# A change to a kernel

A Trainium2 kernel in raw Bass. Each change is traced through the code before it is run; then its result is given, and at the end why.

## The inputs

From the reference program:

~~~python
D_MODEL = 1024
BATCH = 1
SEQ = 256
DEPTH = 2
GRID_W = 64
Q_BLOCK = 128
HEAD_DIM = 64
ROPE_THETA = 10000.0
EPS = 1e-6
NEG_INF = -1e30
A_HEADS = 8
A_KV_HEADS = 2
B_HEADS = 8
B_BRANCHES = ((128, 1), (512, 4), (2048, 16))
NUM_BUCKETS = 32
REL_MAX_DISTANCE = 1024
C_HEADS = 16
C_Q_RANK = 256
C_KV_RANK = 128
C_NOPE_DIM = 64
C_ROPE_DIM = 32
C_V_DIM = 64
D_FF = 4 * D_MODEL
A_Q_W = A_HEADS * HEAD_DIM
A_KV_W = A_KV_HEADS * HEAD_DIM
B_W = B_HEADS * HEAD_DIM
AB_IN_W = A_Q_W + 2 * A_KV_W + 3 * B_W
AB_OUT_IN = A_Q_W + B_W
C_DOWN_W = C_Q_RANK + C_KV_RANK + C_ROPE_DIM
C_QK_DIM = C_NOPE_DIM + C_ROPE_DIM
C_OUT_IN = C_HEADS * C_V_DIM
N_EVEN = (DEPTH + 1) // 2
N_ODD = DEPTH // 2
N_MIXERS = 4
RMS_EPS = 1e-6
D_FF_2 = ((8 * D_MODEL // 3 + 255) // 256) * 256
DA_HEAD_DIM = 64
DA_HEADS = D_MODEL // (2 * DA_HEAD_DIM)
DA_QBLOCK = 128
RT_HEADS = 4
RT_KEY_DIM = D_MODEL // RT_HEADS
RT_VAL_DIM = 2 * RT_KEY_DIM
RT_CHUNK = 128
SG_WIDTH = 3 * D_MODEL
SG_GROUPS = 8
def setup_inputs(seed=0):
    out = dict(first_inputs(seed))
    for name, value in second_inputs(seed + 1).items():
        if name != "x":
            out[name + "_2"] = value
    return out
def setup_inputs(seed=0):
    import zlib
    import numpy as np
    out = dict(_drawn_inputs(seed))
    spreads = {}
    factors = {'norm_mix_g': 4.603,
     'a_q_norm_g': 8.0,
     'a_k_norm_g': 8.0,
     'c_q_norm_g': 8.0,
     'c_kv_norm_g': 4.633,
     'ffn1_norm_2': 3.913,
     'ffn2_norm_2': 5.488,
     'da_q_gain_2': 7.313,
     'da_k_gain_2': 7.709,
     'da_subln_2': 10.739,
     'rt_subln_2': 58.045}
    for name, (base, spread) in spreads.items():
        noise = np.random.default_rng([zlib.crc32(name.encode()), seed]).standard_normal(out[name].shape)
        drawn = base * np.exp(spread * noise) if base else spread * noise
        out[name] = __import__('jax').numpy.asarray(drawn.astype(out[name].dtype))
    for name, factor in factors.items():
        out[name] = (out[name] * factor).astype(out[name].dtype)
    return out
~~~

## The kernel

This version passes the check below. Parts that the changes do not touch are left out, as marked.

~~~python
from contextlib import ExitStack
import math
import numpy as np
import concourse.bass as bass
from concourse import mybir
F32 = mybir.dt.float32
F32R = mybir.dt.float32r
BF16 = mybir.dt.bfloat16
ALU = mybir.AluOpType
ACT = mybir.ActivationFunctionType
AX_X = mybir.AxisListType.X
P = 128
T = 256
TB = T // P
D = 1024
KC = D // P
# ... lines 17 to 22 left out
WARM = 12
FINAL_Q = 4
HD = 64
A_HEADS, B_HEADS, C_HEADS, DA_HEADS, RT_HEADS = 8, 8, 16, 8, 4
C_NOPE, C_ROPE, C_RANK = 64, 32, 256
C_QK = C_NOPE + C_ROPE
RT_DV = 512
D_FF = 4096
D_FF2 = 2816
NB = 32
BRANCHES = ((128, 1), (512, 4), (2048, 16))
LAM_INIT = 0.8 - 0.6 * math.exp(0.0)
REL = 512
WIN = 384
MLP_G = D_FF // IN_W
SWI_G = D_FF2 // IN_W
# ... lines 39 to 44 left out
FIRST = {}
_n = 0
for _name, _count in STAGES:
    FIRST[_name] = _n
# ... lines 49 to 56 left out
C_ID, C_ONES, C_BLK, C_ROTA, C_ROTC, C_FLIP = (k * P for k in range(6))
# ... lines 58 to 64 left out
def after(static, i, step):
    return static if i is None else i * step + static
def program(nc, weights, x, gains, columns, consts, rel_bias, lam, scratch, out):
    with ExitStack() as ctx:
        def sb(name, shape, dt=F32):
            return ctx.enter_context(nc.sbuf_tensor(name, shape, dt))
        def sem(name):
            return ctx.enter_context(nc.semaphore(name))
# ... lines 73 to 76 left out
        xn = sb("xn", [P, TB * D])
        xh = sb("xh", [P, KC, T], F32R)
        xl = sb("xl", [P, KC, T], F32R)
        hid = sb("hid", [P, 3, 2 * T])
        hidh = sb("hidh", [P, 3, 2, T], F32R)
# ... lines 82 to 84 left out
        mats = sb("mats", [P, 5 * P])
# ... lines 86 to 88 left out
        eps = sb("eps", [P, 1])
        ssq = sb("ssq", [P, 3])
        table_sb = sb("table_sb", [P, 1])
        std8 = sb("std8", [P, 2, 8])
        rstd8 = sb("rstd8", [P, 2, 8])
# ... lines 94 to 101 left out
        ls = sb("ls", [P, 8])
        ident, ones, blk, rota, rotc = (mats[:, k * P:(k + 1) * P] for k in range(5))
# ... lines 104 to 107 left out
        up = [ctx.enter_context(nc.psum_tensor(f"up{k}", [P, 512], F32)) for k in range(4)]
        accs = ctx.enter_context(nc.psum_tensor("accs", [P, 4, 512], F32))
# ... lines 110 to 113 left out
        x_loaded = sem("x_loaded")
        gain_loaded = sem("gain_loaded")
        mats_loaded = sem("mats_loaded")
# ... lines 117 to 119 left out
        filled = sem("filled")
# ... lines 121 to 132 left out
        def S(name):
            if name not in SEMS:
                SEMS[name] = sem(name)
            return SEMS[name]
        def W(part, n, k, lo, hi, width=IN_W):
            return part[:, n % SPLIT, k * width + lo:k * width + hi]
        def split_high(act, m, i=None):
            act.wait_ge(raw_loaded[m % RAW], after(16 * (m // RAW + 1), i, 16))
            if m >= SPLIT:
                act.wait_ge(slab_used, after(m - SPLIT + 1, i, RAW))
            nc.scalar.copy(whi[:, m % SPLIT, :], raw[:, m % RAW, :]).then_inc(hi_ready, 1)
        def split_low(dve, m, i=None):
            dve.wait_ge(hi_ready, after(m + 1, i, RAW))
            nc.vector.tensor_tensor(wlo[:, m % SPLIT, :], raw[:, m % RAW, :],
                                    whi[:, m % SPLIT, :].bitcast(F32),
                                    ALU.subtract).then_inc(lo_ready, 1)
# ... lines 149 to 196 left out
        def stay_warm(count):
            for _ in range(count):
                nc.tensor.matmul(up[3][:, :], zero[:, 0:P], zero[:, :], start=True, stop=True)
# ... lines 200 to 222 left out
        def turn_block(pe, q, t):
            for b in (2 * t, 2 * t + 1):
                pe.wait_ge(xn_ready, 3 * q + (1 if t == 0 else b))
                for c in range(4):
                    f = t * D + (4 * (b % 2) + c) * P
                    mm = nc.tensor.transpose(up[b][:, c * P:(c + 1) * P], xn[:, f:f + P], ident)
                mm.then_inc(turned, 1)
# ... lines 230 to 234 left out
        def root_block(act, s, t):
# ... lines 236 to 238 left out
            nc.scalar.activation(std[:, t:t + 1], ssq[:, 2 * t:2 * t + 1], ACT.Sqrt,
                                 bias=half_sum[:, :] if t else eps[:, :],
                                 scale=1.0 / D).then_inc(std_ready, 1)
# ... lines 242 to 247 left out
        def norm_scalar(act, q, s, n):
            nc.scalar.activation(table_sb[:, :], eps[:, :], ACT.Sqrt)
            norms = [s - 1, s] if q == FINAL_Q else [s]
# ... lines 251 to 256 stand in the diff
                if v != norms[0]:
                    square_piece(act, v, 1)
# ... lines 259 to 262 left out
        def scale_block(dve, s, t, dst, factors, done):
            dve.wait_ge(std_ready, tick_block(s, t))
            nc.vector.reciprocal(rstd[:, t:t + 1], std[:, t:t + 1]).then_inc(rstd_ready, 1)
            dve.wait_ge(rstd_ready, tick_block(s, t))
            for block_, lo, hi in PIECES:
                if block_ == t:
                    nc.vector.scalar_tensor_tensor(dst[:, lo:hi], h[:, t, lo:hi], rstd[:, t:t + 1],
                                                   factors[:, lo:hi], ALU.mult, ALU.mult).then_inc(done, 1)
# ... lines 271 to 274 left out
        def take_low(dve, q, t):
            for b in (2 * t, 2 * t + 1):
                dve.wait_ge(xh_ready, 4 * q + b + 1)
                c = 4 * (b % 2)
                nc.vector.tensor_tensor(xl[:, c:c + 4, t * P:(t + 1) * P],
                                        up[b][:, :].rearrange("p (c n) -> p c n", c=4),
                                        xh[:, c:c + 4, t * P:(t + 1) * P].bitcast(F32),
                                        ALU.subtract).then_inc(xl_ready, 1)
        def norm_vector(dve, q, s, n, u=None, factor=1.0):
            def scales(t):
                if q == FINAL_Q:
                    dve.wait_ge(S("final_gain"), 16)
                    scale_block(dve, s - 1, t, h[:, t, :], final_gain, h_ready)
                    if t == 1:
# ... lines 289 to 297 stand in the diff
            half_bias(dve, s - (q == FINAL_Q))
            scales(1)
            take_low(dve, q, 1)
            split_low(dve, n + 1)
        def add_piece(dve, u, p, n, factor):
# ... lines 303 to 312 left out
            nc.vector.scalar_tensor_tensor(
                h[:, t, lo:hi], accs[:, 2 * t + lo // 512:2 * t + hi // 512, :].rearrange("p a n -> p (a n)"),
                factor, h[:, t, lo:hi], ALU.mult, ALU.add).then_inc(h_ready, 1)
        def sum_tokens(dst, squares, heads, first=True, last=True):
            return nc.tensor.matmul(dst, squares, heads, start=first, stop=last)
        def spread(dst, column):
            heads = column.shape[1]
            w = P // heads
            for m in range(heads):
                mm = nc.tensor.matmul(dst[m * w:(m + 1) * w, :], column[:, m:m + 1].broadcast_to([P, w]),
                                      ident, start=True, stop=True)
            return mm
# ... lines 325 to 376 left out
        def ahead(n, name, kind, left):
            count = 2 * MLP_G if kind == "mlp" else 3 * SWI_G
            return n + 2 < SLABS and n < FIRST[name] + count - left
        def feed_scalar(act, name, kind, s, i, per):
# ... lines 381 to 391 left out
            if j == (kind != "mlp"):
                act.wait_ge(S("feed_hidden"), after(FED[name] + g + 1, i, per))
                nc.scalar.copy(hidh[:, g % per, :, :].rearrange("p a n -> p (a n)"),
                               hid[:, g % per, :]).then_inc(S("feed_hidden_high"), 1)
        def feed_vector(dve, name, kind, s, i, per):
# ... lines 397 to 401 left out
            dve.wait_ge(S("feed_act"), after(FED[name] + g + 1, i, per))
# ... lines 403 to 406 left out
            else:
                dve.wait_ge(slab_used, after(n + 1, i, RAW))
                nc.vector.tensor_tensor(hid[:, g % per, :], up[2 * (g % per) + 1][:, :],
                                        hid[:, g % per, :], ALU.mult
                                        ).then_inc(S("feed_hidden"), 1)
            dve.wait_ge(S("feed_hidden_high"), after(FED[name] + g + 1, i, per))
            nc.vector.tensor_tensor(hidl[:, g % per, :, :].rearrange("p a n -> p (a n)"),
# ... lines 414 to 426 stand in the diff
                    if s >= 3:
                        if a["bias"]:
# ... lines 429 to 436 left out
            def turn(u):
                pe.wait_ge(S(nm + "_probs"), TB * (u + 1))
                if u >= 2:
                    pe.wait_ge(S(nm + "_turned_copy"), u - 1)
                for kb in range(TB):
# ... lines 442 to 454 stand in the diff
                mm.then_inc(S(nm + "_o"), 1)
            for u in range(units + 3):
                if u < units:
# ... lines 458 to 460 left out
                if u >= 3:
                    values(u - 3)
                    if a["sub"] and u % 2 == 0:
# ... lines 464 to 480 stand in the diff
                    for b in range(TB):
                        src = prob[:, slot, b * T:(b + 1) * T] if a["bias"] else sbank(s)[:, b * T:(b + 1) * T]
                        nc.scalar.activation(prob[:, slot, b * T:(b + 1) * T], src, ACT.Exp,
                                             bias=nmx[:, s % 4, b:b + 1], scale=a["scale"],
                                             accum_out=den[:, s % 4, b:b + 1]).then_inc(S(nm + "_exp"), 1)
            def turned_copy(u):
# ... lines 487 to 489 left out
                nc.scalar.copy(hid[:, u % 2, :], up[2 + u % 2][:, :]).then_inc(S(nm + "_turned_copy"), 1)
            for u in range(units + 3):
# ... lines 492 to 495 left out
                if u >= 3 and u % 2 == 0:
# ... lines 497 to 500 left out
                    else:
                        nc.scalar.copy(xh[:, a["chunk"] + c, :], accs[:, c % 2, 0:T]
                                       ).then_inc(S(nm + "_o_high"), 1)
        def sub_scalar(act, a, c):
            nm = a["name"]
# ... lines 506 to 537 stand in the diff
                        if u >= ring:
                            dve.wait_ge(S(nm + "_turned"), u - ring + 1)
                        a["bias"](u, prob[:, slot, :], sbank(s), S(nm + "_biased"))
                        dve.wait_ge(S(nm + "_biased"), s + 1)
                        src = prob[:, slot, :].rearrange("p (b n) -> p b n", b=TB)
                    nc.vector.tensor_reduce(mx[:, s % 4, :], src, AX_X, ALU.max).then_inc(S(nm + "_max"), 1)
                    dve.wait_ge(S(nm + "_max"), s + 1)
                    nc.vector.tensor_scalar(nmx[:, s % 4, :], mx[:, s % 4, :], -a["scale"], None,
                                            ALU.mult).then_inc(S(nm + "_neg_max"), 1)
            def back(u):
                s = u * nm_s
                dve.wait_ge(S(nm + "_exp"), TB * nm_s * (u + 1))
                nc.vector.reciprocal(rden[:, s % 4:s % 4 + nm_s, :], den[:, s % 4:s % 4 + nm_s, :]
                                     ).then_inc(S(nm + "_rden"), 1)
                dve.wait_ge(S(nm + "_rden"), u + 1)
# ... lines 553 to 559 stand in the diff
                                            ALU.mult).then_inc(S(nm + ("_first" if nm_s == 2 else "_probs")), 1)
                if nm_s == 2:
# ... lines 562 to 568 left out
            for u in range(units + 3):
                if u < units:
                    front(u)
                if 1 <= u <= units:
# ... lines 573 to 581 stand in the diff
                                                ALU.subtract).then_inc(S(nm + "_o_low"), 1)
        assert (MLP_G - 1) % 3 == 0
        final_gain = hid[:, 1:3, :].rearrange("p a n -> p (a n)")
        sub_rstd = sb("sub_rstd", [P, 2 * T])[:, :]
        sub_o = sb("sub_o", [P, 2 * T])[:, :]
        def head_out(u):
            return accs[64 * (u % 2):64 * (u % 2) + 64, (u // 2) % 2, 0:T]
        def area(chunk, n):
            return big[:, chunk * T:(chunk + n) * T].rearrange("p (c n) -> p c n", n=T)
        qa, ka, qb, kb_ = area(0, 4), area(4, 1), area(5, 4), area(9, 4)
# ... lines 592 to 598 stand in the diff
            for b in range(TB):
                ins = nc.vector.tensor_tensor(dst[:, b * T:(b + 1) * T], src[:, b * T:(b + 1) * T],
                                              toep[:, u, (1 - b) * P:(1 - b) * P + T], ALU.add)
            ins.then_inc(done, 1)
        def bias_da(u, dst, src, done):
# ... lines 604 to 623 stand in the diff
        qr, kr = area(0, 8), xn[:, :].rearrange("p (c n) -> p c n", n=T)
        vr = big[:, 8 * T:24 * T].rearrange("p (t n) -> p t n", t=TB)
        gr = area(24, 16)
        sq2, rs2, qn2, t2 = (xn[:, k * 512:(k + 1) * 512] for k in range(4))
# ... lines 628 to 681 left out
        def ab_scalar(act):
            for s in range(9):
# ... lines 684 to 689 left out
                if s in (1, 3, 5):
                    j, w = s // 2, width(s // 2)
                    act.wait_ge(S("ab_sum"), j + 1)
                    nc.scalar.activation(std8[:, 0, 0:w // HD], accs[:, 0, 0:w // HD], ACT.Sqrt,
                                         bias=eps[:, :], scale=1.0 / HD).then_inc(S("ab_std"), 1)
        def ab_vector(dve):
            for s in range(9):
# ... lines 697 to 711 left out
                if s in (2, 4, 6):
# ... lines 713 to 715 left out
                    for c in range(w // T):
                        nc.vector.tensor_tensor(dst[:, c, :], qn2[:, c * T:(c + 1) * T], cosA,
                                                ALU.mult).then_inc(S("ab_cos"), 1)
                    dve.wait_ge(S("ab_rot"), j + 1)
                    for c in range(w // T):
                        nc.vector.tensor_tensor(t2[:, c * T:(c + 1) * T], accs[:, 1, c * T:(c + 1) * T],
                                                sinA, ALU.mult).then_inc(S("ab_sin"), 1)
# ... lines 723 to 726 left out
                if s in AB_PLAIN:
# ... lines 728 to 732 left out
                        dst = vb[:, :, (s - 7) * IN_W:(s - 6) * IN_W]
                    nc.vector.tensor_copy(dst, up[s % 4][:, :].rearrange("p (c n) -> p c n", c=2)
# ... lines 735 to 753 stand in the diff
                for c in range(4):
                    dve.wait_ge(S("rel_flipped"), 4 * r + c + 1)
                    nc.vector.tensor_copy(toep[:, 4 * r + c, :], up[c][:, 0:WIN]).then_inc(S("rel_taken"), 1)
        heads2 = blk[:, 0:P:HD]
        rel_sb = sb("rel_sb", [NB, B_HEADS])
        hot_sb = sub_rstd[0:NB, :]
        cnt_sb = sub_o[0:B_HEADS, :]
        tab_sb = big[0:B_HEADS, 30 * T:30 * T + REL]
        flip_sb = big[:, 32 * T:32 * T + P]
        n_c = FIRST["c_in"]
        qrot = hid[:, :, :].rearrange("p a n -> p (a n)")
        cqh, cql, ckh, ckl = hidh[:, 0, :, :], hidl[:, 0, :, :], hidh[:, 1, 0, :], hidl[:, 1, 0, :]
# ... lines 766 to 780 stand in the diff
                pe.wait_ge(lo_ready, n + 1)
                for j in range(6):
# ... lines 783 to 814 left out
        def c_scalar(act):
            split_high(act, n_c + 2)
            act.wait_ge(slab_used, n_c + 1)
            nc.scalar.activation(sq2, up[0][:, :], ACT.Square).then_inc(S("c_sq"), 1)
            split_high(act, n_c + 3)
            act.wait_ge(slab_used, n_c + 2)
            nc.scalar.copy(rs2[:, T:2 * T], up[1][:, T:2 * T]).then_inc(S("c_kr"), 1)
# ... lines 822 to 831 stand in the diff
            act.wait_ge(S("c_x"), 2)
            nc.scalar.copy(ckh, sq2[:, 0:T]).then_inc(S("c_xh"), 1)
            for w in range(14):
# ... lines 835 to 845 left out
                if w < 6 and w % 3 == 2:
                    if w == 5:
                        act.wait_ge(S("c_qmul"), 4)
                    nc.scalar.copy(qrot[:, 0:512], bank[:, :]).then_inc(S("c_taken"), 1)
# ... lines 850 to 855 left out
                else:
                    t, hf = (w - 10) // 2, (w - 10) % 2
                    nc.scalar.copy(vc[:, t, hf * 512:hf * 512 + 512], bank[:, :]).then_inc(S("c_taken"), 1)
        def c_vector(dve):
# ... lines 860 to 867 stand in the diff
                                                     ALU.mult, ALU.mult)
            ins.then_inc(S("c_x"), 1)
            dve.wait_ge(S("c_xh"), 1)
# ... lines 871 to 879 stand in the diff
            nc.vector.tensor_tensor(ckl, sq2[:, 0:T], ckh.bitcast(F32), ALU.subtract).then_inc(S("c_xl"), 1)
            dve.wait_ge(S("c_krot"), 1)
            dve.wait_ge(S("c_kr"), 1)
            nc.vector.tensor_tensor(sub_o[:, 0:T], rs2[:, T:2 * T], cosC, ALU.mult).then_inc(S("c_kmul"), 1)
            nc.vector.tensor_tensor(sub_o[:, T:2 * T], accs[:, 2, 0:T], sinC, ALU.mult).then_inc(S("c_kmul"), 1)
# ... lines 885 to 887 left out
            for s in range(2):
# ... lines 889 to 891 left out
                for c in range(2):
                    nc.vector.tensor_tensor(qrot[:, 512 + c * T:512 + (c + 1) * T], accs[:, 3, c * T:(c + 1) * T],
                                            sinC, ALU.mult).then_inc(S("c_qmul"), 1)
                    nc.vector.tensor_tensor(qrot[:, 1024 + c * T:1024 + (c + 1) * T], qrot[:, c * T:(c + 1) * T],
                                            cosC, ALU.mult).then_inc(S("c_qmul"), 1)
# ... lines 897 to 907 left out
        DA_JOB = {0: 0, 1: 1, 3: 2, 4: 3}
        def da_tensor(pe):
            def turn_of_six(i):
                for j in range(6):
# ... lines 912 to 928 left out
                    if j - 1 in DA_JOB:
                        pe.wait_ge(S("da_rstd"), after(b + 1, i, 4))
                        for m in range(4):
                            mm = spread(accs[:, b % 2, m * P:(m + 1) * P], rstd8[:, b % 2, 2 * m:2 * m + 2])
                        mm.then_inc(S("da_spread"), 1)
# ... lines 934 to 937 left out
        def da_scalar(act):
            with act.Fori(0, 2) as i:
                for j in range(6):
                    n = n_d + j
                    split_high(act, n + 2, i)
                    if j - 1 in DA_JOB:
                        b = DA_JOB[j - 1]
                        act.wait_ge(S("da_sum"), after(b + 1, i, 4))
                        nc.scalar.activation(std8[:, b % 2, :], accs[:, b % 2, 0:8], ACT.Sqrt,
                                             bias=eps[:, :], scale=1.0 / HD).then_inc(S("da_std"), 1)
                    if j in DA_JOB:
                        b = DA_JOB[j]
# ... lines 950 to 955 stand in the diff
                for j in range(6):
                    n = n_d + j
                    split_low(dve, n + 2, i)
                    if j - 1 in DA_JOB:
                        b = DA_JOB[j - 1]
# ... lines 961 to 968 stand in the diff
                        nc.vector.scalar_tensor_tensor(dst, BANKS6[j - 1], g, rs, ALU.mult, ALU.mult
                                                       ).then_inc(S("da_free"), 1)
                    if j % 3 == 2:
                        dve.wait_ge(slab_used, after(n + 1, i, RAW))
# ... lines 973 to 976 left out
                        ins.then_inc(S("da_free"), 1)
        def lambda_scalar(act):
            act.wait_ge(S("lam_sums"), 2)
            nc.scalar.activation(ls[:, 2:4], ls[:, 0:2], ACT.Exp).then_inc(S("lam_exp"), 1)
        def lambda_vector(dve):
            dve.wait_ge(lam_loaded, 16)
            for k in range(2):
                nc.vector.tensor_tensor_reduce(sub_rstd[:, k * HD:(k + 1) * HD], lamb[:, 2 * k * HD:(2 * k + 1) * HD],
                                               lamb[:, (2 * k + 1) * HD:(2 * k + 2) * HD], 1.0, 0.0,
                                               ALU.mult, ALU.add, ls[:, k:k + 1]).then_inc(S("lam_sums"), 1)
            dve.wait_ge(S("lam_exp"), 1)
            nc.vector.tensor_tensor(ls[:, 5:6], ls[:, 3:4], ls[:, 2:3], ALU.subtract).then_inc(S("lam_step"), 1)
            dve.wait_ge(S("lam_step"), 1)
            nc.vector.tensor_scalar(ls[:, 3:4], ls[:, 5:6], -LAM_INIT, None, ALU.add).then_inc(S("lam_step"), 1)
            nc.vector.tensor_scalar(ls[:, 4:5], cols[:, G_SUB:G_SUB + 1], 1.0 - LAM_INIT, None,
                                    ALU.mult).then_inc(S("lam_step"), 1)
# ... lines 993 to 1091 left out
        def ret_scalar(act):
            for u in range(RT_HEADS):
# ... lines 1094 to 1100 left out
                nc.scalar.activation(std8[:, u % 2, 0:TB], up[u % 2][:, 0:TB], ACT.Sqrt, bias=eps[:, :],
                                     scale=1.0 / RT_DV).then_inc(S("r_std"), 1)
# ... lines 1103 to 1112 left out
        def ret_vector(dve):
# ... lines 1114 to 1121 left out
            for u in range(RT_HEADS):
# ... lines 1123 to 1129 left out
                for c in range(4):
                    nc.vector.scalar_tensor_tensor(
                        sqr[c // 2][:, (c % 2) * T:(c % 2 + 1) * T], up[2 + c // 2][:, (c % 2) * T:(c % 2 + 1) * T],
                        cols[:, G_RT + 4 * u + c:G_RT + 4 * u + c + 1], hid[:, 2, T:2 * T], ALU.mult,
                        ALU.mult).then_inc(S("r_normed"), 1)
# ... lines 1135 to 1143 left out
                for c in range(2):
                    xs = slice(4 * (u % 2) + 2 * c, 4 * (u % 2) + 2 * c + 2)
                    ins = nc.vector.tensor_tensor(xl[:, xs, :].rearrange("p c n -> p (c n)"), sqr[c][:, :],
                                                  xh[:, xs, :].rearrange("p c n -> p (c n)").bitcast(F32),
                                                  ALU.subtract)
                ins.then_inc(S("r_low"), 1)
                if u + 1 < RT_HEADS:
                    split_low(dve, n_ro + 2 * u + 2)
# ... lines 1152 to 1163 stand in the diff
                split_high(act, FIRST[name] + s + 2)
        def out_vector(dve, name):
            for s in range(2):
                split_low(dve, FIRST[name] + s + 2)
# ... lines 1168 to 1174 stand in the diff
            with sp.Fori(0, turns) as i:
                for j in range(RAW):
                    sp.wait_ge(lo_ready, i * RAW + (j + 1))
                    sp.dma_start(raw[:, j, :], weights[bass.ds(i * RAW + (RAW + j), 1), :, :].rearrange(
                        "a p n -> p (a n)")).then_inc(raw_loaded[j], 16)
            for n in range((turns + 1) * RAW, SLABS):
                sp.wait_ge(lo_ready, n - RAW + 1)
                sp.dma_start(raw[:, n % RAW, :], weights[n]).then_inc(raw_loaded[n % RAW], 16)
            for t in range(TB):
                sp.wait_ge(h_ready, tick(11, 2 * t))
                sp.dma_start(out[0, t * P:(t + 1) * P, :], h[:, t, :]).then_inc(out_stored, 16)
            sp.wait_ge(out_stored, 16 * TB)
        @block.gpsimd
        def _(pool):
            nc.gpsimd.memset(zero[:, :], 0.0).then_inc(filled, 1)
            nc.gpsimd.memset(eps[:, :], EPS).then_inc(filled, 1)
            pool.dma_start(gain[:, :], gains[0:1, :].broadcast_to([P, D])).then_inc(gain_loaded, 16)
            pool.dma_start(cols[:, :], columns).then_inc(cols_loaded, 16)
            pool.dma_start(lamb[:, :], lam.broadcast_to([P, 4 * HD])).then_inc(lam_loaded, 16)
            pool.wait_ge(S("rel_sum"), 1)
# ... lines 1195 to 1204 stand in the diff
                pool.dma_start(gain[:, :], gains[s:s + 1, :].broadcast_to([P, D])).then_inc(gain_loaded, 16)
                if q == 2:
                    pool.wait_ge(S("c_krope"), 1)
                    for u in range(C_HEADS):
# ... lines 1209 to 1212 left out
                    pool.dma_start(final_gain, gains[4:5, :].broadcast_to([P, D])).then_inc(S("final_gain"), 16)
                if q == 6:
                    pool.wait_ge(S("d_biased"), 2 * DA_HEADS)
# ... lines 1216 to 1231 stand in the diff
            attend_scalar(act, att_b)
            out_scalar(act, "ab_out")
            norm_scalar(act, 1, 1, FIRST["mlp0"])
# ... lines 1235 to 1241 left out
            norm_scalar(act, FINAL_Q, 5, FIRST["swi0"])
            run_feed(act, "swi0", "swi", feed_scalar)
            norm_scalar(act, 5, 6, FIRST["da_in"])
# ... lines 1245 to 1250 stand in the diff
            norm_scalar(act, 7, 8, FIRST["swi2"])
            run_feed(act, "swi2", "swi", feed_scalar)
            norm_scalar(act, 8, 9, FIRST["rt_in"])
            rt_scalar(act)
            ret_scalar(act)
            norm_scalar(act, 9, 10, FIRST["swi3"])
# ... lines 1257 to 1265 stand in the diff
            toeplitz_vector(dve)
            attend_vector(dve, att_a)
            attend_vector(dve, att_b)
# ... lines 1269 to 1277 left out
            norm_vector(dve, FINAL_Q, 5, FIRST["swi0"], 3)
            run_feed(dve, "swi0", "swi", feed_vector)
            norm_vector(dve, 5, 6, FIRST["da_in"], 4, 0.5)
            da_vector(dve)
# ... lines 1282 to 1287 stand in the diff
            norm_vector(dve, 7, 8, FIRST["swi2"], 6, 0.5)
            run_feed(dve, "swi2", "swi", feed_vector)
            norm_vector(dve, 8, 9, FIRST["rt_in"], 7, 0.5)
            rt_vector(dve)
            ret_vector(dve)
            norm_vector(dve, 9, 10, FIRST["swi3"], 8)
            run_feed(dve, "swi3", "swi", feed_vector)
            for p in range(len(PIECES)):
# ... lines 1296 to 1305 stand in the diff
            toeplitz_tensor(pe)
            attend_tensor(pe, att_a)
            attend_tensor(pe, att_b)
# ... lines 1309 to 1314 left out
            attend_tensor(pe, att_c)
            out_tensor(pe, "c_out", ["c_o_low"], [8], 3)
            run_feed_tensor(pe, "mlp1", "mlp", 3, FINAL_Q)
            run_feed_tensor(pe, "swi0", "swi", FINAL_Q, 5)
# ... lines 1319 to 1324 stand in the diff
            rt_tensor(pe)
            ret_tensor(pe)
# ... lines 1327 to 1343 left out
def constants():
# ... lines 1345 to 1353 left out
    count = sum((np.abs(rel) <= w // (2 * d) * d) & (rel % d == 0) for w, d in BRANCHES)
# ... lines 1355 to 1451 left out
~~~

## The check

Each version is built for the chip and then run in the instruction-level simulator with its race detector on. The run must end, and the outputs must be finite and agree with the reference within bounds. A version can fail by a data race, a semaphore race, a deadlock, NaN or inf, wrong values, a read of memory that it has not written, or a refusal by the build. The simulator fills memory that was never written with NaN and refuses most reads of bytes that still belong to an earlier tile.

## Change 1, to the kernel above

~~~diff
--- before.py
+++ after.py
@@ -251,6 +251,8 @@
             for v in norms:
                 square_piece(act, v, 0)
                 root_block(act, v, 0)
+            if q == 0:
+                split_high(act, n)
             take_high(act, q, 0)
             square_piece(act, norms[0], 1)
             for v in norms:
@@ -289,9 +291,12 @@
                         half_bias(dve, s)
                 dve.wait_ge(gain_loaded, 16 * (q + 1))
                 scale_block(dve, s, t, xn[:, t * D:(t + 1) * D], gain[:, :], xn_ready)
-            split_low(dve, n)
+            if q > 0:
+                split_low(dve, n)
             add_piece(dve, u, 0, n, factor)
             scales(0)
+            if q == 0:
+                split_low(dve, n)
             add_piece(dve, u, 1, n, factor)
             take_low(dve, q, 0)
             add_piece(dve, u, 2, n, factor)
@@ -414,13 +419,13 @@
                                     hid[:, g % per, :],
                                     hidh[:, g % per, :, :].rearrange("p a n -> p (a n)").bitcast(F32),
                                     ALU.subtract).then_inc(S("feed_hidden_low"), 1)
-        prob = xn[:, :].rearrange("p (s n) -> p s n", n=TB * T)
-        PROBS = 4
+        prob4 = xn[:, :].rearrange("p (s n) -> p s n", n=TB * T)
         def sbank(s):
             return (up[0][:, :], up[1][:, :], accs[:, 3, :])[s % 3]
         def attend_tensor(pe, a):
-            nm, nm_s, units = a["name"], a["maps"], a["units"]
-            ring = PROBS // nm_s
+            nm, nm_s, units, prob = a["name"], a["maps"], a["units"], a["prob"]
+            slots = prob.shape[1]
+            ring = slots // nm_s
             def scores(u):
                 for m in range(nm_s):
                     s = u * nm_s + m
@@ -442,13 +447,13 @@
                     for b in range(TB):
                         mm = nc.tensor.transpose(
                             up[2 + u % 2][:, kb * T + b * P:kb * T + (b + 1) * P],
-                            prob[:, u * nm_s % PROBS, b * T + kb * P:b * T + (kb + 1) * P], ident)
+                            prob[:, u * nm_s % slots, b * T + kb * P:b * T + (kb + 1) * P], ident)
                 mm.then_inc(S(nm + "_turned"), 1)
             def values(u):
                 pe.wait_ge(S(nm + "_turned_copy"), u + 1)
                 c = u // 2
                 if c >= 2 and u % 2 == 0:
-                    pe.wait_ge(S(nm + "_o_low"), c - 1)
+                    pe.wait_ge(S(nm + ("_kept" if a["sub"] else "_o_low")), c - 1)
                 for kb in range(TB):
                     mm = nc.tensor.matmul(a["o"](u), a["v"](u, kb), hid[:, u % 2, kb * T:(kb + 1) * T],
                                           start=kb == 0, stop=kb == TB - 1)
@@ -464,17 +469,23 @@
                         sub_sum(pe, a, (u - 3) // 2)
         def sub_sum(pe, a, c):
             pe.wait_ge(S(a["name"] + "_sq"), c + 1)
-            if c >= 1:
-                pe.wait_ge(S(a["name"] + "_sub_std"), c)
-            nc.tensor.matmul(accs[:, 2, :], ones, hid[:, 2, :],
-                             start=True, stop=True).then_inc(S(a["name"] + "_sub_sum"), 1)
+            for m in range(4):
+                mm = sum_tokens(accs[:, 2, 4 * c + m:4 * c + m + 1], hid[:, 2, m * P:(m + 1) * P], ones[:, 0:1])
+            mm.then_inc(S(a["name"] + "_sub_sum"), 1)
+        def sub_tensor(pe):
+            pe.wait_ge(S("d_sub_rstd"), 1)
+            for c in range(4):
+                for m in range(4):
+                    mm = spread(up[c][:, m * P:(m + 1) * P], rstd16[:, 4 * c + m:4 * c + m + 1])
+                mm.then_inc(S("d_sub_spread"), 1)
         def attend_scalar(act, a):
-            nm, nm_s, units = a["name"], a["maps"], a["units"]
-            ring = PROBS // nm_s
+            nm, nm_s, units, prob = a["name"], a["maps"], a["units"], a["prob"]
+            slots = prob.shape[1]
+            ring = slots // nm_s
             def exps(u):
                 for m in range(nm_s):
                     s = u * nm_s + m
-                    slot = s % PROBS
+                    slot = s % slots
                     act.wait_ge(S(nm + "_neg_max"), s + 1)
                     if not a["bias"] and u >= ring:
                         act.wait_ge(S(nm + "_turned"), u - ring + 1)
@@ -506,32 +517,37 @@
             if c >= 1:
                 act.wait_ge(S(nm + "_sub_sum"), c)
             nc.scalar.activation(hid[:, 2, :], accs[:, c % 2, :], ACT.Square).then_inc(S(nm + "_sq"), 1)
-            act.wait_ge(S(nm + "_sub_sum"), c + 1)
-            if c >= 1:
-                act.wait_ge(S(nm + "_o_low"), c)
-            nc.scalar.activation(sub_rstd, accs[:, 2, :], ACT.Sqrt, bias=eps[:, :],
-                                 scale=1.0 / P).then_inc(S(nm + "_sub_std"), 1)
-            act.wait_ge(S(nm + "_sub_o"), c + 1)
-            nc.scalar.copy(xh[:, 2 * c:2 * c + 2, :].rearrange("p a n -> p (a n)"), sub_o
-                           ).then_inc(S(nm + "_o_high"), 1)
-        def sub_vector(dve, a, c):
-            nm = a["name"]
-            dve.wait_ge(S(nm + "_sub_std"), c + 1)
-            nc.vector.reciprocal(sub_rstd, sub_rstd).then_inc(S(nm + "_sub_rstd"), 1)
-            dve.wait_ge(S(nm + "_sub_rstd"), c + 1)
-            nc.vector.scalar_tensor_tensor(sub_o, accs[:, c % 2, :], ls[:, 4:5], sub_rstd,
-                                           ALU.mult, ALU.mult).then_inc(S(nm + "_sub_o"), 1)
-            dve.wait_ge(S(nm + "_o_high"), c + 1)
-            nc.vector.tensor_tensor(xl[:, 2 * c:2 * c + 2, :].rearrange("p a n -> p (a n)"), sub_o,
-                                    xh[:, 2 * c:2 * c + 2, :].rearrange("p a n -> p (a n)").bitcast(F32),
-                                    ALU.subtract).then_inc(S(nm + "_o_low"), 1)
+            nc.scalar.copy(kept[:, c, :], accs[:, c % 2, :]).then_inc(S(nm + "_kept"), 1)
+        std16, rstd16 = (v[:, :, :].rearrange("p a n -> p (a n)") for v in (std8, rstd8))
+        kept = prob4
+        def sub_root(act):
+            act.wait_ge(S("d_sub_sum"), 4)
+            nc.scalar.activation(std16, accs[:, 2, 0:16], ACT.Sqrt, bias=eps[:, :],
+                                 scale=1.0 / P).then_inc(S("d_sub_std"), 1)
+            for c in range(4):
+                act.wait_ge(S("d_sub_o"), c + 1)
+                nc.scalar.copy(xh[:, 2 * c:2 * c + 2, :].rearrange("p a n -> p (a n)"), kept[:, c, :]
+                               ).then_inc(S("d_o_high"), 1)
+        def sub_vector(dve):
+            dve.wait_ge(S("d_sub_std"), 1)
+            nc.vector.reciprocal(rstd16, std16).then_inc(S("d_sub_rstd"), 1)
+            dve.wait_ge(S("d_kept"), 4)
+            for c in range(4):
+                dve.wait_ge(S("d_sub_spread"), c + 1)
+                nc.vector.scalar_tensor_tensor(kept[:, c, :], kept[:, c, :], ls[:, 4:5], up[c][:, :],
+                                               ALU.mult, ALU.mult).then_inc(S("d_sub_o"), 1)
+                dve.wait_ge(S("d_o_high"), c + 1)
+                nc.vector.tensor_tensor(xl[:, 2 * c:2 * c + 2, :].rearrange("p a n -> p (a n)"), kept[:, c, :],
+                                        xh[:, 2 * c:2 * c + 2, :].rearrange("p a n -> p (a n)").bitcast(F32),
+                                        ALU.subtract).then_inc(S("d_o_low"), 1)
         def attend_vector(dve, a):
-            nm, nm_s, units = a["name"], a["maps"], a["units"]
-            ring = PROBS // nm_s
+            nm, nm_s, units, prob = a["name"], a["maps"], a["units"], a["prob"]
+            slots = prob.shape[1]
+            ring = slots // nm_s
             def front(u):
                 for m in range(nm_s):
                     s = u * nm_s + m
-                    slot = s % PROBS
+                    slot = s % slots
                     dve.wait_ge(S(nm + "_scores"), s + 1)
                     src = sbank(s).rearrange("p (b n) -> p b n", b=TB)
                     if a["bias"]:
@@ -553,7 +569,7 @@
                 if nm_s == 2:
                     nc.vector.tensor_scalar(rlam[:, u % 2, :], rden[:, s % 4 + 1, :], ls[:, 3:4], None,
                                             ALU.mult).then_inc(S(nm + "_rlam"), 1)
-                p0 = s % PROBS
+                p0 = s % slots
                 for b in range(TB):
                     pb = prob[:, p0, b * T:(b + 1) * T]
                     nc.vector.tensor_scalar(pb, pb, rden[:, s % 4, b:b + 1], None,
@@ -573,9 +589,7 @@
                     back(u - 1)
                 if u >= 3 and u % 2 == 0:
                     c = (u - 3) // 2
-                    if a["sub"]:
-                        sub_vector(dve, a, c)
-                    else:
+                    if not a["sub"]:
                         dve.wait_ge(S(nm + "_o_high"), c + 1)
                         nc.vector.tensor_tensor(xl[:, a["chunk"] + c, :], accs[:, c % 2, 0:T],
                                                 xh[:, a["chunk"] + c, :].bitcast(F32),
@@ -592,7 +606,8 @@
         va = big[:, 13 * T:14 * T].rearrange("p (t n) -> p t n", t=TB)
         vb = big[:, 14 * T:18 * T].rearrange("p (t n) -> p t n", t=TB)
         toep = big[:, 18 * T:18 * T + B_HEADS * WIN].rearrange("p (h n) -> p h n", h=B_HEADS)
-        toep_rev = hid[:, :, :].rearrange("p a n -> p (a n)")[:, 0:4 * WIN]
+        toep_rev = [hid[:, :, :].rearrange("p a n -> p (a n)")[:, 0:4 * WIN],
+                    hidh[:, :, :, :].rearrange("p s a n -> p (s a n)")[:, 0:4 * WIN].bitcast(F32)]
         def half(u):
             return slice(64 * (u % 2), 64 * (u % 2) + 64)
         def bias_b(u, dst, src, done):
@@ -604,20 +619,20 @@
             slope = 2.0 ** (-8.0 * (u + 1) / DA_HEADS)
             nc.vector.scalar_tensor_tensor(dst, dist, slope * 8.0, src[:, :], ALU.mult,
                                            ALU.add).then_inc(done, 1)
-        att_a = dict(name="a", maps=1, units=A_HEADS, bias=None, scale=HD ** -0.5, chunk=0, sub=False,
+        att_a = dict(name="a", maps=1, prob=prob4, units=A_HEADS, bias=None, scale=HD ** -0.5, chunk=0, sub=False,
                      qk=lambda u, m: (qa[half(u), u // 2, :], ka[half(u), 0, :]),
                      v=lambda u, kb: va[:, kb, 64 * (u % 2):64 * (u % 2) + 64], o=head_out)
-        att_b = dict(name="b", maps=1, units=B_HEADS, bias=bias_b, scale=HD ** -0.5, chunk=4, sub=False,
+        att_b = dict(name="b", maps=1, prob=prob4, units=B_HEADS, bias=bias_b, scale=HD ** -0.5, chunk=4, sub=False,
                      qk=lambda u, m: (qb[half(u), u // 2, :], kb_[half(u), u // 2, :]),
                      v=lambda u, kb: vb[:, kb, 64 * u:64 * u + 64], o=head_out)
         qc, kc = area(0, 16), area(16, 16)
         vc = big[:, 32 * T:40 * T].rearrange("p (t n) -> p t n", t=TB)
-        att_c = dict(name="c", maps=1, units=C_HEADS, bias=None, scale=C_QK ** -0.5, chunk=0, sub=False,
+        att_c = dict(name="c", maps=1, prob=prob4, units=C_HEADS, bias=None, scale=C_QK ** -0.5, chunk=0, sub=False,
                      qk=lambda u, m: (qc[0:C_QK, u, :], kc[0:C_QK, u, :]),
                      v=lambda u, kb: vc[:, kb, 64 * u:64 * u + 64], o=head_out)
         qd, kd = area(0, 8), area(8, 8)
         vd = big[:, 16 * T:24 * T].rearrange("p (t n) -> p t n", t=TB)
-        att_d = dict(name="d", maps=2, units=DA_HEADS, bias=bias_da, scale=HD ** -0.5, chunk=0, sub=True,
+        att_d = dict(name="d", maps=2, prob=area(24, 16).rearrange("p (s a) n -> p s (a n)", a=2), units=DA_HEADS, bias=bias_da, scale=HD ** -0.5, chunk=0, sub=True,
                      qk=lambda u, m: (qd[half(m), u, :], kd[half(m), u, :]),
                      v=lambda u, kb: vd[:, kb, P * u:P * u + P],
                      o=lambda u: accs[:, (u // 2) % 2, (u % 2) * T:(u % 2 + 1) * T])
@@ -735,19 +750,20 @@
                                           ).then_inc(S("ab_plain"), 1)
         def table_tensor(pe):
             pe.wait_ge(S("rel_loaded"), 48)
-            nc.tensor.matmul(up[0][0:B_HEADS, :], rel_sb[:, :], hot_sb[:, :], start=True,
+            nc.tensor.matmul(accs[0:B_HEADS, 3, :], rel_sb[:, :], hot_sb[:, :], start=True,
                              stop=True).then_inc(S("rel_table"), 1)
         def toeplitz_tensor(pe):
+            pe.wait_ge(S("flip_loaded"), 16)
             for r in range(2):
                 pe.wait_ge(S("rel_read"), 16 * (r + 1))
                 for c in range(4):
-                    mm = nc.tensor.matmul(up[c][:, 0:WIN], flip_sb, toep_rev[:, c * WIN:(c + 1) * WIN],
+                    mm = nc.tensor.matmul(up[c][:, 0:WIN], flip_sb, toep_rev[r][:, c * WIN:(c + 1) * WIN],
                                           start=True, stop=True)
                     mm.then_inc(S("rel_flipped"), 1)
                 pe.wait_ge(S("rel_taken"), 4 * (r + 1))
         def table_vector(dve):
             dve.wait_ge(S("rel_table"), 1)
-            nc.vector.scalar_tensor_tensor(tab_sb[:, :], up[0][0:B_HEADS, :], 8.0, cnt_sb[:, :],
+            nc.vector.scalar_tensor_tensor(tab_sb[:, :], accs[0:B_HEADS, 3, :], 8.0, cnt_sb[:, :],
                                            ALU.mult, ALU.add).then_inc(S("rel_sum"), 1)
         def toeplitz_vector(dve):
             for r in range(2):
@@ -766,15 +782,22 @@
         def c_tensor(pe):
             first_slabs(pe, n_c, 2)
             pe.wait_ge(S("c_sq"), 1)
-            for c in range(2):
-                mm = nc.tensor.matmul(accs[:, 0, 0:T], ones, sq2[:, c * T:(c + 1) * T], start=c == 0,
-                                      stop=c == 1)
+            for t in range(TB):
+                for c in range(2):
+                    mm = sum_tokens(accs[:, 0, t:t + 1], sq2[:, c * T + t * P:c * T + (t + 1) * P],
+                                    ones[:, 0:1], c == 0, c == 1)
             mm.then_inc(S("c_sum"), 1)
             pe.wait_ge(S("c_sq"), 2)
-            nc.tensor.matmul(accs[:, 1, 0:T], ones, rs2[:, 0:T], start=True, stop=True
-                             ).then_inc(S("c_sum"), 1)
+            for t in range(TB):
+                mm = sum_tokens(accs[:, 1, t:t + 1], rs2[:, t * P:(t + 1) * P], ones[:, 0:1])
+            mm.then_inc(S("c_sum"), 1)
             nc.tensor.matmul(accs[:, 2, 0:T], rotc, rs2[:, T:2 * T], start=True, stop=True
                              ).then_inc(S("c_krot"), 1)
+            for v in range(2):
+                pe.wait_ge(S("c_rstd"), v + 1)
+                for t in range(TB):
+                    mm = spread(accs[:, v, t * P:(t + 1) * P], rstd8[:, v, t:t + 1])
+                mm.then_inc(S("c_spread"), 1)
             pe.wait_ge(S("c_xl"), 2)
             for s in range(2):
                 n = n_c + 2 + s
@@ -822,10 +845,10 @@
             act.wait_ge(S("c_kr"), 1)
             nc.scalar.activation(rs2[:, 0:T], up[1][:, 0:T], ACT.Square).then_inc(S("c_sq"), 1)
             act.wait_ge(S("c_sum"), 1)
-            nc.scalar.activation(qn2[:, 0:T], accs[:, 0, 0:T], ACT.Sqrt, bias=eps[:, :],
+            nc.scalar.activation(std8[:, 0, 0:TB], accs[:, 0, 0:TB], ACT.Sqrt, bias=eps[:, :],
                                  scale=1.0 / C_RANK).then_inc(S("c_std"), 1)
             act.wait_ge(S("c_sum"), 2)
-            nc.scalar.activation(qn2[:, T:2 * T], accs[:, 1, 0:T], ACT.Sqrt, bias=eps[:, :],
+            nc.scalar.activation(std8[:, 1, 0:TB], accs[:, 1, 0:TB], ACT.Sqrt, bias=eps[:, :],
                                  scale=1.0 / P).then_inc(S("c_std"), 1)
             act.wait_ge(S("c_x"), 1)
             nc.scalar.copy(cqh.rearrange("p a n -> p (a n)"), t2).then_inc(S("c_xh"), 1)
@@ -860,8 +883,12 @@
             split_low(dve, n_c + 2)
             split_low(dve, n_c + 3)
             dve.wait_ge(S("c_std"), 1)
-            nc.vector.reciprocal(qn2[:, 0:T], qn2[:, 0:T]).then_inc(S("c_rstd"), 1)
-            dve.wait_ge(S("c_rstd"), 1)
+            nc.vector.reciprocal(rstd8[:, 0, 0:TB], std8[:, 0, 0:TB]).then_inc(S("c_rstd"), 1)
+            dve.wait_ge(S("c_std"), 2)
+            nc.vector.reciprocal(rstd8[:, 1, 0:TB], std8[:, 1, 0:TB]).then_inc(S("c_rstd"), 1)
+            dve.wait_ge(S("c_spread"), 1)
+            nc.vector.tensor_copy(qn2[:, 0:T], accs[:, 0, 0:T]).then_inc(S("c_root"), 1)
+            dve.wait_ge(S("c_root"), 1)
             for c in range(2):
                 ins = nc.vector.scalar_tensor_tensor(t2[:, c * T:(c + 1) * T], up[0][:, c * T:(c + 1) * T],
                                                      cols[:, G_CQ + c:G_CQ + c + 1], qn2[:, 0:T],
@@ -871,9 +898,9 @@
             nc.vector.tensor_tensor(cql.rearrange("p a n -> p (a n)"), t2,
                                     cqh.rearrange("p a n -> p (a n)").bitcast(F32),
                                     ALU.subtract).then_inc(S("c_xl"), 1)
-            dve.wait_ge(S("c_std"), 2)
-            nc.vector.reciprocal(qn2[:, T:2 * T], qn2[:, T:2 * T]).then_inc(S("c_rstd"), 1)
-            dve.wait_ge(S("c_rstd"), 2)
+            dve.wait_ge(S("c_spread"), 2)
+            nc.vector.tensor_copy(qn2[:, T:2 * T], accs[:, 1, 0:T]).then_inc(S("c_root"), 1)
+            dve.wait_ge(S("c_root"), 2)
             nc.vector.scalar_tensor_tensor(sq2[:, 0:T], up[1][:, 0:T], cols[:, G_CKV:G_CKV + 1],
                                            qn2[:, T:2 * T], ALU.mult, ALU.mult).then_inc(S("c_x"), 1)
             dve.wait_ge(S("c_xh"), 2)
@@ -950,6 +977,12 @@
                         act.wait_ge(slab_used, after(n + 1, i, RAW))
                         nc.scalar.activation(xn[:, (b % 2) * 512:(b % 2 + 1) * 512], BANKS6[j], ACT.Square
                                              ).then_inc(S("da_sq"), 1)
+                    if j - 1 in DA_JOB:
+                        b = DA_JOB[j - 1]
+                        act.wait_ge(S("da_spread"), after(b + 1, i, 4))
+                        act.wait_ge(S("da_free"), after((5, 6, 7, 8)[b], i, 6))
+                        nc.scalar.copy(xn[:, 1024 + (b % 2) * 512:1536 + (b % 2) * 512],
+                                       accs[:, b % 2, :]).then_inc(S("da_root"), 1)
         def da_vector(dve):
             dve.sem_inc(S("da_free"), 6)
             with dve.Fori(0, 2) as i:
@@ -961,8 +994,6 @@
                         rs = xn[:, 1024 + (b % 2) * 512:1536 + (b % 2) * 512]
                         dve.wait_ge(S("da_std"), after(b + 1, i, 4))
                         nc.vector.reciprocal(rstd8[:, b % 2, :], std8[:, b % 2, :]).then_inc(S("da_rstd"), 1)
-                        dve.wait_ge(S("da_spread"), after(b + 1, i, 4))
-                        nc.vector.tensor_copy(rs, accs[:, b % 2, :]).then_inc(S("da_root"), 1)
                         dve.wait_ge(S("da_root"), after(b + 1, i, 4))
                         dst = big[:, bass.ds(i * (4 * T) + (2 * (b // 2) + 8 * (b % 2)) * T, 2 * T)]
                         g = cols[:, G_DQ + b % 2:G_DQ + b % 2 + 1]
@@ -1152,12 +1183,17 @@
         def features(c):
             return (lambda k: xh[:, c + k, :]), (lambda k: xl[:, c + k, :])
         def out_tensor(pe, name, done, count, q):
-            for d, c in zip(done, count):
-                pe.wait_ge(S(d), c)
+            if done[0] != "d_o_low":
+                for d, c in zip(done, count):
+                    pe.wait_ge(S(d), c)
             for s in range(2):
                 n = FIRST[name] + s
                 pe.wait_ge(lo_ready, n + 1)
+                if done[0] == "d_o_low":
+                    pe.wait_ge(S("d_o_low"), s + 1)
                 project_out(n, *features(2 * s), first=s == 0).then_inc(slab_used, 1)
+            if done[0] == "d_o_low":
+                pe.wait_ge(S("d_o_low"), 4)
             last_slabs(pe, FIRST[name] + 2, features(4), features(6), q)
         def out_scalar(act, name):
             for s in range(3):
@@ -1168,7 +1204,8 @@
         block = ctx.enter_context(nc.Block())
         @block.sync
         def _(sp):
-            sp.dma_start(h[:, :, :], x[0].rearrange("(t p) n -> p t n", p=P)).then_inc(x_loaded, 16)
+            for t in range(TB):
+                sp.dma_start(h[:, t, :], x[0, t * P:(t + 1) * P, :]).then_inc(x_loaded, 16)
             for n in range(RAW):
                 sp.dma_start(raw[:, n, :], weights[n]).then_inc(raw_loaded[n], 16)
             turns = SLABS // RAW - 1
@@ -1195,10 +1232,8 @@
             pool.dma_start(scratch[:, :], tab_sb[:, :]).then_inc(S("rel_stored"), 16)
             pool.wait_ge(S("rel_stored"), 16)
             for r in range(2):
-                if r:
-                    pool.wait_ge(S("rel_flipped"), 4)
                 src = bass.AP(scratch.tensor, 4 * r * REL, [[1, P], [REL, 4], [1, WIN]])
-                pool.dma_start(toep_rev.rearrange("p (h n) -> p h n", h=4), src).then_inc(S("rel_read"), 16)
+                pool.dma_start(toep_rev[r].rearrange("p (h n) -> p h n", h=4), src).then_inc(S("rel_read"), 16)
             for q in range(1, 10):
                 pool.wait_ge(xn_ready, 3 * q)
                 s = q if q < FINAL_Q else q + 1
@@ -1216,16 +1251,15 @@
                     pool.dma_start(tabs[:, :], consts[:, C_DEC:C_ALL]).then_inc(S("decay_loaded"), 16)
         @block.scalar
         def _(act):
+            act.dma_start(mats[:, :], consts[:, 0:5 * P]).then_inc(mats_loaded, 16)
             act.dma_start(rel_sb[:, :], rel_bias).then_inc(S("rel_loaded"), 16)
             act.dma_start(hot_sb, consts[0:NB, C_HOT:C_HOT + REL]).then_inc(S("rel_loaded"), 16)
             act.dma_start(cnt_sb, consts[0:B_HEADS, C_CNT:C_CNT + REL]).then_inc(S("rel_loaded"), 16)
-            act.dma_start(mats[:, :], consts[:, 0:5 * P]).then_inc(mats_loaded, 16)
-            act.dma_start(flip_sb[:, :], consts[:, C_FLIP:C_FLIP + P]).then_inc(mats_loaded, 16)
+            act.dma_start(flip_sb[:, :], consts[:, C_FLIP:C_FLIP + P]).then_inc(S("flip_loaded"), 16)
             act.dma_start(tabs[:, 0:C_DEC - C_TAB], consts[:, C_TAB:C_DEC]).then_inc(tabs_loaded, 16)
             act.wait_ge(filled, 2)
-            act.wait_ge(x_loaded, 16)
+            act.wait_ge(x_loaded, 16 * TB)
             act.sem_inc(h_ready, len(PIECES))
-            split_high(act, 0)
             norm_scalar(act, 0, 0, FIRST["ab_in"])
             ab_scalar(act)
             attend_scalar(act, att_a)
@@ -1245,6 +1279,7 @@
             da_scalar(act)
             lambda_scalar(act)
             attend_scalar(act, att_d)
+            sub_root(act)
             out_scalar(act, "da_out")
             norm_scalar(act, 6, 7, FIRST["swi1"])
             run_feed(act, "swi1", "swi", feed_scalar)
@@ -1257,9 +1292,9 @@
             run_feed(act, "swi3", "swi", feed_scalar)
         @block.vector
         def _(dve):
+            norm_vector(dve, 0, 0, FIRST["ab_in"])
             dve.wait_ge(S("rel_loaded"), 48)
             table_vector(dve)
-            norm_vector(dve, 0, 0, FIRST["ab_in"])
             dve.wait_ge(cols_loaded, 16)
             dve.wait_ge(tabs_loaded, 16)
             ab_vector(dve)
@@ -1282,6 +1317,7 @@
             lambda_vector(dve)
             dve.wait_ge(S("lam_step"), 3)
             attend_vector(dve, att_d)
+            sub_vector(dve)
             out_vector(dve, "da_out")
             norm_vector(dve, 6, 7, FIRST["swi1"], 5)
             run_feed(dve, "swi1", "swi", feed_vector)
@@ -1296,10 +1332,11 @@
                 add_piece(dve, 9, p, SLABS, 0.5)
         @block.tensor
         def _(pe):
+            pe.wait_ge(filled, 1)
+            stay_warm(WARM)
+            pe.wait_ge(mats_loaded, 16)
+            turn_block(pe, 0, 0)
             table_tensor(pe)
-            pe.wait_ge(mats_loaded, 32)
-            pe.wait_ge(filled, 1)
-            turn_block(pe, 0, 0)
             ab_tensor(pe)
             pe.wait_ge(S("ab_plain"), 6)
             pe.wait_ge(S("ab_roped"), 3)
@@ -1319,6 +1356,7 @@
             da_tensor(pe)
             pe.wait_ge(S("da_free"), 18)
             attend_tensor(pe, att_d)
+            sub_tensor(pe)
             out_tensor(pe, "da_out", ["d_o_low"], [4], 6)
             run_feed_tensor(pe, "swi1", "swi", 6, 7)
             run_feed_tensor(pe, "swi2", "swi", 7, 8)
~~~

### Trace

1. Hunks in order.
   - `norm_scalar` and `norm_vector`: for q == 0, slab 0 is split later (`hi_ready`, `lo_ready`).
   - Attention: `PROBS` becomes `slots = prob.shape[1]`. `values` waits on `_kept` when `sub` is set.
   - `sub_sum` writes 4 columns of accs bank 2. New `sub_tensor`, `sub_root` and `sub_vector` use up[0..3], `std8`/`rstd8` as 16 columns, and `kept` in xn.
   - `toep_rev` becomes two buffers, hid and hidh. `att_d` probabilities move to `area(24, 16)`.
   - The table matmul moves to accs bank 3. `flip_loaded` is a new semaphore.
   - The c norms use column sums, `rstd8`, `c_spread` and `c_root`.
   - The da root copy moves to ACT with a `da_free` wait.
   - `out_tensor` waits `d_o_low` in steps. The x load becomes two DMAs.
   - Pool loses `if r: pool.wait_ge(S("rel_flipped"), 4)`.
   - ACT DMAs, the DVE start and the PE start are reordered.

2. Startup deadlock? PE waits `filled` 1, warms up[3], waits `mats_loaded` 16, and `turn_block(pe, 0, 0)` waits `xn_ready` 1. ACT issues its DMAs, waits `x_loaded` 32, then does squares, `root_block`, `split_high(act, n)` and `take_high`. DVE runs `scales(0)`, which needs std from ACT, then `split_low`, which needs `hi_ready` 1. ACT reaches that split before it needs anything further from DVE. `take_high` needs the transposes, which PE issues after `xn_ready`. The table matmul needs only `rel_loaded` 48, the total of three DMAs. No cycle appears here.

3. x load: two DMAs share `x_loaded`, and the wait is `16 * TB` = 32. Only both complete loads reach 32, so no partial count passes.

4. Table: `accs[0:B_HEADS, 3, :]` is written by PE before `rel_table` and read by DVE after it. The printed ab code uses accs banks 0 and 1. The first printed later use of bank 3 is `sbank`, after the toeplitz work. The rest of `ab_tensor` is left out.

5. Toeplitz buffers. hidh per partition is 3*2*256 = 1536 elements and 4*WIN = 4*384 = 1536, so the view fits exactly, and bitcast F32 keeps 4 bytes. Separate buffers remove the WAR between the second DMA and the first four matmuls, so the dropped wait is safe as far as the bytes go.

6. Does the dropped wait also separate counts? Pool now runs `rel_stored` >= 16, then issues DMA r=0 into hid and DMA r=1 into hidh with nothing between them, each with `.then_inc(S("rel_read"), 16)`. PE at r=0 runs `pe.wait_ge(S("rel_read"), 16 * (r + 1))`, that is 16, then reads `toep_rev[0]`. By the Trainium skill's DMA page, a DMA's 16 is made of increments by engines that finish independently, and two DMAs in flight on one semaphore can fill each other's count. The page warns of exactly this wait, and it also says that DMAs on one queue do not complete in order. For example, 15 increments from DMA 0 and 1 from DMA 1 meet the wait with a share of hid still missing.

7. Could something else order the two DMAs? Before the change, `rel_flipped` 4 came from matmuls that themselves waited for `rel_read` 16, so DMA 1 could not start before DMA 0 had ended. Now pool has no wait on `rel_read` or `rel_flipped` between r=0 and r=1. PE's new `flip_loaded` wait concerns another DMA. The r=1 wait for 32 is sound, being the total. The r=0 wait is open.

8. Is such a shared count normal elsewhere in this code? `raw_loaded` has one semaphore per slot. `rel_loaded` and `out_stored` are awaited at their totals. Each `gain` DMA comes after `xn_ready` of the previous norm, which itself waited `gain_loaded`. So the r=0 wait differs from all of these.

9. c norms. `sum_tokens` for t=0 opens and closes before t=1 starts in accs bank 0, so the cleared bits hurt nothing. With one column, `spread` has w = 128 and gives each token's value on all partitions. DVE takes both reciprocals, and PE spreads after `c_rstd` 1 and 2. ACT has read the sums before `c_std`, so overwriting bank 0 is ordered. ACT waits `c_x` only after both std writes, so there is no cycle.

10. da loop. `da_free` starts at 6. In trip i, the values reached are b0 7+6i, b1 8+6i, v 9+6i, b2 10+6i, b3 11+6i, v 12+6i. The rs half for b0 was last read by b2 of the previous trip, at 4+6i; the wait is 5+6i. b1 needs 5+6i and waits 6+6i. b2 needs 7+6i and waits 7+6i. b3 needs and waits 8+6i. In trip 0, 5 and 6 are already met; in trip 1, b0's 11 comes from b3 at j=5 of trip 0, whose root ACT had already issued. WAR is covered.

11. att_d. `area(24, 16)` gives 8 slots of 512, beyond vd at 16..24; ring = 4. The 4-deep `nmx` and `den` hold two units. Before `front(u)`, DVE has run `back(u-2)`, which waited `_exp`, and ACT's exps for u wait for `_neg_max`. These stay ordered without the tighter old ring.

12. Sub norm. c = 0..3 at u = 4, 6, 8, 10, giving columns 4c+m = 0..15. `d_kept` c-1 guards accs reuse by `values`. up[0..3] are written after `d_sub_rstd`, by when the scores and turned copies have been read. `d_o_low` s+1 matches chunks 2s and 2s+1, and 4 precedes the rest.

13. Weighing. The one open fault is the `rel_read` wait for 16, which increments of either of two unordered in-flight DMAs can meet. It comes early, before attention b, and follows from the program's structure on every schedule. A possible consequence is a racing read of `toep_rev[0]`, but the ambiguous wait itself comes first. No deadlock or build refusal was found in the printed lines. The forecast is a semaphore race on `rel_read`.

Verdict before the run: it fails with a semaphore race (chance of passing: 8 in 100).

### Result

The version failed with a semaphore race.

~~~text
SemaphoreRace: PE (I-4080) waits for semaphore $129 rel_read >= 16, which can be met by Pool (I-146) (incremented it to 16) and also by Pool (I-147) (incremented it to 32): on hardware the wait may pass after either.
~~~

## Trying a fix

Step 6 found it: PE's wait for `rel_read` >= 16 is met by Pool I-146 or I-147, both in flight. The second read needs its own count; `rel_stored`, already awaited at 16 by Pool, can carry it to 32 without another semaphore or the old wait.

~~~diff
--- before.py
+++ after.py
@@ -756,5 +756,5 @@
             pe.wait_ge(S("flip_loaded"), 16)
             for r in range(2):
-                pe.wait_ge(S("rel_read"), 16 * (r + 1))
+                pe.wait_ge(S(("rel_read", "rel_stored")[r]), 16 * (r + 1))
                 for c in range(4):
                     mm = nc.tensor.matmul(up[c][:, 0:WIN], flip_sb, toep_rev[r][:, c * WIN:(c + 1) * WIN],
@@ -1234,5 +1234,6 @@
             for r in range(2):
                 src = bass.AP(scratch.tensor, 4 * r * REL, [[1, P], [REL, 4], [1, WIN]])
-                pool.dma_start(toep_rev[r].rearrange("p (h n) -> p h n", h=4), src).then_inc(S("rel_read"), 16)
+                pool.dma_start(toep_rev[r].rearrange("p (h n) -> p h n", h=4), src).then_inc(
+                    S(("rel_read", "rel_stored")[r]), 16)
             for q in range(1, 10):
                 pool.wait_ge(xn_ready, 3 * q)
~~~

Only the first read now raises `rel_read` to 16, and only the second raises `rel_stored` from 16 to 32, after Pool's own wait for 16. Both waits are therefore unambiguous while both DMAs stay in flight. A left-out use of either semaphore could conflict, and later attention or norm code may hide a second fault, since the run stopped early. A pass is the likelier outcome. Chance of passing: 75 in 100.

The patched version passed the check.

The run confirms the repair: each of PE's waits can now be met only after its own load has landed, and both `toep_rev` loads may still be in flight together, so this cures the fault and gives up no overlap. `rel_stored` now counts the table's store and the second load, a looser name only. The startup reorder and the deferred sub norm passed only together with the rest; the patched version was not run on a chip.

## Why change 1 failed

The deciding rule is in the Trainium skill's page on DMA: only a DMA's full increment means that its data has landed, and two DMAs in flight on one semaphore can fill each other's count. The removed `pool.wait_ge(S("rel_flipped"), 4)` had kept the second load from starting early. The page reports such stale reads on trn2, so a chip can be harmed as well (not run for this kernel).

The trace in hindsight. Step 6 decided it; step 7 closed the alternatives by showing that the removed wait was the only printed order between the two loads, and step 8 contrasted the other DMA semaphores.

The patched version passes with all the remaining changes in place, so in the simulator the startup order, the table's move to `accs` bank 3, the c norms, the da root copy and the deferred sub norm hold together. Step 4 rested partly on left-out lines of `ab_tensor`, as it said. The trace named no second fault, and the run showed none.

To carry over. When a change lets two DMAs be in flight together, for example by doubling a buffer and removing the wait between them, check whether both increment one semaphore that is awaited below their total. Separate buffers do not separate the counts.
